# A change to a kernel

A Trainium2 kernel in Tile. Each change is traced through the code before it is run; then its result is given, and at the end why.

## The inputs

From the reference program:

~~~python
D_MODEL = 1024
BATCH = 1
SEQ = 256
DEPTH = 1
D_MIX = D_MODEL
ATTN_HEADS = 8
HEAD_DIM = 64
D_ATTN = ATTN_HEADS * HEAD_DIM
CONV_GROUPS = 8
D_CONV = D_MIX - D_ATTN
CONV_WIDTH = 3
IDX_HEADS = 8
IDX_DIM = 64
MAX_TOPK = 256
Q_BLOCK = 128
PEER_HEADS = 8
PEER_KEYS = 128
PEER_EXPERTS = PEER_KEYS * PEER_KEYS
PEER_HALF = 128
PEER_QDIM = 2 * PEER_HALF
PEER_TOPK = 16
EPS = 1e-6
SPLITS = [D_ATTN, D_ATTN, D_ATTN, D_CONV, D_CONV, D_CONV, IDX_HEADS * IDX_DIM, IDX_DIM, IDX_HEADS]
D_IN = sum(SPLITS)
kernel_name = "hybrid_dsa_shortconv_peer_block"
_drawn_inputs = setup_inputs
def setup_inputs(seed: int = 0) -> dict:
    key = jax.random.key(seed)
    ks = jax.random.split(key, 20)
    f32 = jnp.float32
    nrm = lambda k, shape, s: jax.random.normal(k, shape, f32) * s
    return {
        "x": nrm(ks[0], (BATCH, SEQ, D_MODEL), 1.0),
        "c": nrm(ks[1], (BATCH, D_MODEL), 1.0),
        "norm1_w": 1.0 + nrm(ks[2], (D_MODEL,), 0.02),
        "norm2_w": 1.0 + nrm(ks[3], (D_MODEL,), 0.02),
        "w_ada": nrm(ks[4], (D_MODEL, 6 * D_MODEL), D_MODEL ** -0.5),
        "b_ada": nrm(ks[5], (6 * D_MODEL,), 0.02),
        "w_in": nrm(ks[6], (D_MODEL, D_IN), D_MODEL ** -0.5),
        "q_norm_w": 1.0 + nrm(ks[7], (HEAD_DIM,), 0.02),
        "k_norm_w": 1.0 + nrm(ks[8], (HEAD_DIM,), 0.02),
        "conv_w": nrm(ks[9], (CONV_WIDTH, D_CONV), CONV_WIDTH ** -0.5),
        "conv_b": nrm(ks[10], (D_CONV,), 0.01),
        "attn_out_norm_w": 1.0 + nrm(ks[11], (D_ATTN,), 0.02),
        "conv_out_norm_w": 1.0 + nrm(ks[12], (D_CONV,), 0.02),
        "w_out": nrm(ks[13], (D_MIX, D_MODEL), D_MIX ** -0.5),
        "peer_wq": nrm(ks[14], (D_MODEL, PEER_HEADS * PEER_QDIM), D_MODEL ** -0.5),
        "peer_subkeys": nrm(ks[15], (PEER_HEADS, 2, PEER_KEYS, PEER_HALF), PEER_HALF ** -0.5),
        "peer_u": nrm(ks[16], (PEER_EXPERTS, D_MODEL), D_MODEL ** -0.5),
        "peer_v": nrm(ks[17], (PEER_EXPERTS, D_MODEL), PEER_HEADS ** -0.5),
    }
def setup_inputs(seed=0):
    import zlib
    import numpy as np
    out = dict(_drawn_inputs(seed))
    spreads = {}
    factors = {'norm2_w': 10.736,
     'q_norm_w': 8.0,
     'k_norm_w': 8.0,
     'conv_b': 8.0,
     'attn_out_norm_w': 12.183,
     'conv_out_norm_w': 13.36}
    for name, (base, spread) in spreads.items():
        noise = np.random.default_rng([zlib.crc32(name.encode()), seed]).standard_normal(out[name].shape)
        drawn = base * np.exp(spread * noise) if base else spread * noise
        out[name] = __import__('jax').numpy.asarray(drawn.astype(out[name].dtype))
    for name, factor in factors.items():
        out[name] = (out[name] * factor).astype(out[name].dtype)
    return out
~~~

## The kernel

This version passes the check below.

~~~python
from contextlib import ExitStack
import numpy as np
import concourse.bass as bass
import concourse.tile as tile
from concourse import mybir
F32 = mybir.dt.float32
F32R = mybir.dt.float32r
I32 = mybir.dt.int32
U32 = mybir.dt.uint32
AF = mybir.ActivationFunctionType
OP = mybir.AluOpType
AX = mybir.AxisListType
PSUM = bass.MemoryType.PSUM
D = 1024
L = 256
KD = D // 128
NT = L // 128
H = 8
HD = 64
EPS = 1e-6
NEG = -3.4028234663852886e38
HID = -1.0e30
IDX_TOPK = 64
IDX_SCALE = (64 ** -0.5) * (8 ** -0.5)
ATT_SCALE = HD ** -0.5
NJ = 128
PAIRS = [16 // (a + 1) for a in range(16)]
NC2 = sum(PAIRS)
GT = 4
AHEAD = 2
NF = 8
FULL = (6, 9, 12, 15, 20)
ADA_AFTER = {4: 2, **{n: 1 for n in range(23) if n != 4}}
MIX = [("c", 0), ("c", 1), ("c", 2), ("v", 0), ("v", 1), ("c", 3)]
STARTS = (0, 6, 7)
LATE = 6
PACE = {}
WARM = (20, 18)
BUDGET1 = 1.4
BUDGET = 1.38
J0 = 64
def layout(a):
    o = {}
    o["x"] = a["x"][0]
    o["ct"] = a["c"][0].reshape(KD, 128).T
    o["c_row"] = a["c"].reshape(1, D)
    w_ada = a["w_ada"].reshape(KD, 128, 6, D)
    o["w_gate"] = w_ada.transpose(2, 0, 1, 3)[[2, 5]]
    w_mod = a["w_ada"].reshape(D, 6, KD, 128).transpose(1, 2, 3, 0)
    o["w_mod"] = w_mod[[1, 0, 4, 3]]
    b_ada = a["b_ada"].reshape(6, D)
    o["b_gate"] = b_ada[[2, 5]]
    cols = [b_ada[1], b_ada[0], b_ada[4], b_ada[3], a["norm1_w"], a["norm2_w"]]
    o["cols"] = np.stack(cols).reshape(6, KD, 128).transpose(2, 0, 1)
    w = a["w_in"].reshape(KD, 128, -1)
    q, k, v, cb, cc, cx, iq = (w[:, :, i * 512:(i + 1) * 512] for i in range(7))
    ik = w[:, :, 3584:3648]
    iw = w[:, :, 3648:3656]
    def stat(z):
        n = z.shape[2] // 128
        return z.reshape(KD, 128, n, 128).transpose(2, 1, 0, 3)
    first = np.concatenate([stat(np.concatenate([ik] + [iw] * 8, axis=2)), stat(iq), stat(q)])
    o["w_first"] = first[:NF].transpose(2, 1, 0, 3)
    o["w_q3"] = first[NF:]
    o["w_c"] = np.stack([stat(cc), stat(cx), stat(cb)], axis=1)
    kv = np.stack([k, v])
    o["w_kv"] = kv.reshape(2, 2, 4, 128, 2, 256).transpose(0, 4, 1, 3, 2, 5)
    o["aow"] = a["attn_out_norm_w"].reshape(1, 512)
    o["qk_w"] = np.stack([np.tile(a["q_norm_w"], 2), np.tile(a["k_norm_w"], 2)], axis=1)
    o["conv"] = np.stack([a["conv_w"][0], a["conv_w"][1], a["conv_w"][2], a["conv_b"],
                          a["conv_out_norm_w"]]).reshape(5, 4, 128).transpose(2, 1, 0)
    o["w_out"] = a["w_out"].reshape(KD, 128, D)
    o["wq"] = stat(a["peer_wq"].reshape(KD, 128, 2048))
    o["sk"] = a["peer_subkeys"].reshape(16, 128, 128).transpose(2, 0, 1)
    o["pu"] = a["peer_u"].reshape(128, 128, KD, 128).transpose(1, 3, 2, 0)
    o["pv"] = a["peer_v"].reshape(128, 128, D).transpose(1, 0, 2)
    return {n: np.ascontiguousarray(z) for n, z in o.items()}
def flat(ap):
    return ap.rearrange("p a b -> p (a b)")
def body(tc, i, out):
    nc = tc.nc
    ctx = ExitStack()
    def pool(name, bufs=1, **kw):
        return ctx.enter_context(tc.tile_pool(name=name, bufs=bufs, **kw))
    keep = pool("keep")
    raws = pool("raws", 3)
    his = pool("his", 3)
    los = pool("los", 3)
    p_acc = pool("p_acc", 4, space=PSUM)
    p_mm = pool("p_mm", 2, space=PSUM)
    p_g = pool("p_g", 2, space=PSUM)
    raw_pools = [raws]
    turn = [0]
    count = [-1]
    def load(src):
        turn[0] += 1
        raw = raw_pools[turn[0] % len(raw_pools)].tile([128, D], F32, name="raw")
        nc.sync.dma_start(out=raw, in_=src)
        return raw
    def split(hi, lo, src):
        nc.scalar.copy(hi, src)
        nc.vector.tensor_tensor(lo, src, hi.bitcast(F32), op=OP.subtract)
    def mm3(ps, a, b, first, last):
        nc.tensor.matmul(ps, a[0], b[0], start=first, stop=False)
        nc.tensor.matmul(ps, a[0], b[1], start=False, stop=False)
        nc.tensor.matmul(ps, a[1], b[0], start=False, stop=last)
    def warm(n):
        ps = p_g.tile([128, 128], F32, name="pg")
        for _ in range(n):
            nc.tensor.matmul(ps, ones, ones, start=True, stop=True)
    queue = []
    loaded = []
    ahead = []
    def pump(depth):
        while queue and len(loaded) < depth:
            src, use = queue.pop(0)
            loaded.append((load(src), use))
    def advance():
        pump(1)
        raw, use = loaded.pop(0)
        if use is not None:
            use(raw)
            return
        count[0] += 1
        if count[0] in FULL:
            ahead.append((raw,))
            return
        hi = his.tile([128, D], F32R, name="hi")
        lo = los.tile([128, D], F32R, name="lo")
        split(hi, lo, raw)
        ahead.append((hi, lo))
    def fill(n=AHEAD, depth=1):
        while (queue or loaded) and len(ahead) < n:
            pump(depth)
            advance()
        pump(depth)
    def take():
        fill(1)
        return ahead.pop(0)
    ct = keep.tile([128, KD], F32, name="ct")
    nc.sync.dma_start(out=ct, in_=i["ct"])
    ones = keep.tile([128, 128], F32, name="ones")
    nc.vector.memset(ones, 1.0)
    iota = keep.tile([128, 128], F32, name="iota")
    nc.gpsimd.iota(iota, pattern=[[1, 128]], base=0, channel_multiplier=0,
                   allow_small_or_imprecise_dtypes=True)
    ident = keep.tile([128, 128], F32, name="ident")
    nc.gpsimd.affine_select(out=ident, in_=ones, pattern=[[-1, 128]], compare_op=OP.is_equal,
                            fill=0.0, base=0, channel_multiplier=1)
    eps = keep.tile([128, 1], F32, name="eps")
    nc.vector.memset(eps, EPS)
    sc = keep.tile([128, KD], F32, name="sc")
    xs = keep.tile([128, NT, D], F32, name="xs")
    gate2 = keep.tile([128, D], F32, name="gate2")
    h2h = keep.tile([128, KD, L], F32R, name="h2h")
    h2l = keep.tile([128, KD, L], F32R, name="h2l")
    p1 = ExitStack()
    p1.enter_context(tc.manual_schedule())
    def pool1(name, bufs=1, **kw):
        return p1.enter_context(tc.tile_pool(name=name, bufs=bufs, **kw))
    raws1 = pool1("raws1", 3)
    a1 = pool1("a1")
    wk = pool1("wk", 2)
    w1 = pool1("w1")
    raw_pools.append(raws1)
    def rstd(dst, ssq, n):
        nc.scalar.activation(out=dst, in_=ssq, func=AF.Sqrt, scale=1.0 / n, bias=eps)
        nc.vector.reciprocal(dst, dst)
    cr = a1.tile([128, D], F32, name="cr")
    nc.sync.dma_start(out=cr, in_=i["c_row"].broadcast_to([128, D]))
    nc.scalar.activation(out=cr, in_=cr, func=AF.Silu)
    nc.scalar.activation(out=sc, in_=ct, func=AF.Silu)
    for tb in range(NT):
        nc.sync.dma_start(out=xs[:, tb], in_=i["x"][tb * 128:(tb + 1) * 128])
    cols = a1.tile([128, 6, KD], F32, name="cols")
    nc.gpsimd.dma_start(out=cols, in_=i["cols"])
    gate1 = a1.tile([128, D], F32, name="gate1")
    nc.gpsimd.memset(gate1, 0.0)
    nc.gpsimd.dma_start(out=gate1[0:1], in_=i["b_gate"][0:1])
    qkw2 = a1.tile([128, 2], F32, name="qkw2")
    nc.gpsimd.dma_start(out=qkw2, in_=i["qk_w"])
    cw = a1.tile([128, 4, 5], F32, name="cw")
    nc.gpsimd.dma_start(out=cw, in_=i["conv"])
    aow = a1.tile([128, 512], F32, name="aow")
    nc.gpsimd.dma_start(out=aow, in_=i["aow"].broadcast_to([128, 512]))
    mc = a1.tile([128, 4, KD], F32, name="mc")
    def mod_col(m, k):
        def use(raw):
            nc.vector.tensor_tensor_reduce(out=raw, in0=raw, in1=cr, scale=1.0, scalar=0.0,
                                           op0=OP.mult, op1=OP.add, accum_out=mc[:, m, k:k + 1])
        return use
    def add_row(acc, k):
        def use(raw):
            nc.vector.scalar_tensor_tensor(acc, raw, sc[:, k:k + 1], acc, op0=OP.mult, op1=OP.add)
        return use
    def ready_cols(m, s):
        nc.vector.scalar_tensor_tensor(mc[:, m, s], mc[:, m, s], 1.0, cols[:, m, s], op0=OP.add, op1=OP.add)
        nc.vector.tensor_tensor(mc[:, m, s], mc[:, m, s], cols[:, 4 + m // 2, s], op=OP.mult)
        nc.vector.tensor_tensor(mc[:, m + 1, s], mc[:, m + 1, s], cols[:, m + 1, s], op=OP.add)
    side = []
    xr = a1.tile([128, NT], F32, name="xr")
    ss2 = a1.tile([128, NT, 2], F32, name="ss2")
    h1 = [a1.tile([128, KD, L], F32R, name=n) for n in ("h1h", "h1l")]
    hT = a1.tile([128, KD, L], F32, name="hT")
    def normed(tb):
        nc.vector.tensor_tensor(xr[:, tb:tb + 1], ss2[:, tb, 0:1], ss2[:, tb, 1:2], op=OP.add)
        rstd(xr[:, tb:tb + 1], xr[:, tb:tb + 1], D)
        dg = wk.tile([128, 128], F32, name="dg")
        nc.vector.tensor_scalar(dg, ident, xr[:, tb:tb + 1], None, op0=OP.mult)
        return dg
    def sumsq(tb, g):
        s = slice(g * 512, (g + 1) * 512)
        jk = wk.tile([128, 512], F32, name="jk")
        nc.scalar.activation(out=jk, in_=xs[:, tb, s], func=AF.Square, accum_out=ss2[:, tb, g:g + 1])
    def transposed(pt, tb, g, dg):
        for k in range(4):
            c = (g * 4 + k) * 128
            nc.tensor.matmul(pt[:, k], xs[:, tb, c:c + 128], dg, start=True, stop=True)
    pf = [p_acc.tile([128, 2, L], F32, name="acc") for _ in range(NF // 2)]
    def low(k):
        nc.vector.tensor_tensor(h1[1][:, k], hT[:, k], h1[0][:, k].bitcast(F32), op=OP.subtract)
    def chunk(k):
        def use(raw):
            ready_cols(0, slice(k, k + 1))
            v = hT[:, k]
            nc.scalar.activation(out=v, in_=v, func=AF.Identity, scale=mc[:, 0, k:k + 1], bias=mc[:, 1, k:k + 1])
            nc.scalar.copy(h1[0][:, k], v)
            for n in range(NF):
                nc.tensor.matmul(pf[n // 2][:, n % 2], raw[:, n * 128:n * 128 + 128], v,
                                 start=k == 0 and n % 2 == 0, stop=k == KD - 1 and n % 2 == 1)
            if k:
                low(k - 1)
        return use
    W = [(i["w_kv"][0, u, kh].rearrange("p k c -> p (k c)"), None) for u in range(2) for kh in range(2)]
    W += [(i["w_q3"][0].rearrange("p k c -> p (k c)"), None)]
    for z, n in MIX:
        if z == "c":
            W += [(i["w_c"][n, z].rearrange("p k c -> p (k c)"), None) for z in range(3)]
        else:
            W += [(i["w_kv"][1, n, kh].rearrange("p k c -> p (k c)"), None) for kh in range(2)]
    W += [(i["w_out"][n], None) for n in range(KD)]
    W += [(i["wq"][hp].rearrange("p k c -> p (k c)"), None) for hp in range(16)]
    W += [(i["pu"][j].rearrange("p k c -> p (k c)"), None) for j in range(NJ)]
    ada = [(i["w_gate"][0, k], add_row(gate1, k)) for k in range(KD)]
    ada += [(i["w_mod"][m, k], mod_col(m, k)) for m in (2, 3) for k in range(KD)]
    for k in range(KD):
        queue.append((i["w_mod"][0, k], mod_col(0, k)))
        queue.append((i["w_mod"][1, k], mod_col(1, k)))
        queue.append((i["w_first"][k].rearrange("p n c -> p (n c)"), chunk(k)))
    for n, w in enumerate(W):
        queue.append(w)
        for _ in range(ADA_AFTER.get(n, 0)):
            queue.append(ada.pop(0))
    assert not ada
    for j in range(NJ):
        if j >= 16 and j % 8 == 0 and j < 80:
            k = (j - 16) // 8
            queue.append((i["w_gate"][1, k], add_row(gate2, k)))
        queue.append((i["pv"][j], None))
    pump(6)
    for tb in range(NT):
        for g in range(2):
            sumsq(tb, g)
    advance()
    dgs = [normed(tb) for tb in range(NT)]
    for tb in range(NT):
        for g in range(2):
            pt = p_mm.tile([128, 4, 128], F32, name="mm")
            transposed(pt, tb, g, dgs[tb])
            nc.scalar.copy(hT[:, g * 4:g * 4 + 4, tb * 128:tb * 128 + 128], pt)
    for n in range(1, 3 * KD):
        pump(6)
        advance()
    low(KD - 1)
    fill(AHEAD, 6)
    wa = pool1("wa", 2)
    a2 = pool1("a2")
    iqT = a1.tile([128, 4, L], F32, name="iqT")
    ikT = a1.tile([128, L], F32, name="ikT")
    iwT = a1.tile([128, L], F32, name="iwT")
    iwt = a1.tile([128, NT, 8], F32, name="iwt")
    kn = a1.tile([128, NT, 512], F32, name="kn")
    vt = a1.tile([128, NT, 512], F32, name="vt")
    kT = a1.tile([128, 4, L], F32, name="kT")
    qT = a1.tile([128, 4, L], F32, name="qT")
    ssk = a1.tile([128, NT, H], F32, name="ssk")
    rk = a1.tile([128, NT, H], F32, name="rk")
    rq = a1.tile([128, NT, H], F32, name="rq")
    qkw = a1.tile([128, 1], F32, name="qkw")
    nc.vector.tensor_scalar(qkw, qkw2[:, 0:1], qkw2[:, 1:2], ATT_SCALE, op0=OP.mult, op1=OP.mult)
    blk = a1.tile([128, 2], F32, name="blk")
    nc.vector.memset(blk, 0.0)
    nc.vector.memset(blk[0:64, 0:1], 1.0)
    nc.vector.memset(blk[64:128, 1:2], 1.0)
    ymh = a1.tile([128, KD, L], F32R, name="ymh")
    yml = a1.tile([128, KD, L], F32R, name="yml")
    yc = a1.tile([128, 4, L], F32, name="yc")
    rc = a1.tile([128, L], F32, name="rc")
    ysq = kn.rearrange("p t (n c) -> p (t n) c", c=L)
    SS = [128 * (tb + 1) for tb in range(NT)]
    TS = [slice(tb * 128, tb * 128 + 128) for tb in range(NT)]
    isc = [a1.tile([128, SS[tb]], F32, name=f"isc{tb}") for tb in range(NT)]
    mb = [a1.tile([128, SS[tb]], F32, name=f"mb{tb}") for tb in range(NT)]
    state = {}
    done = set()
    def four(k):
        pp = (p_g, p_mm)[(k // 2) % 2]
        return pp, ("pg", "mm")[(k // 2) % 2]
    def indexer():
        ps = p_mm.tile([128, NT, 8], F32, name="mm")
        for tb in range(NT):
            nc.tensor.matmul(ps[:, tb], iwT[64:72, TS[tb]], ident[64:72, 64:72], start=True, stop=True)
        nc.vector.tensor_scalar(iwt, ps, IDX_SCALE, None, op0=OP.mult)
        yield 1
        prev = []
        for hp in range(5):
            cur = []
            if hp < 4:
                n = 0
                for h in (2 * hp, 2 * hp + 1):
                    for tb in range(NT):
                        p = slice((h % 2) * 64, (h % 2) * 64 + 64)
                        pp, tag = four(n)
                        n += 1
                        sp = pp.tile([128, SS[tb]], F32, name=tag)
                        nc.tensor.matmul(sp, iqT[p, hp, TS[tb]], ikT[p, :SS[tb]], start=True, stop=True)
                        cur.append((h, tb, sp))
            nxt = []
            for h, tb, sp in cur:
                rl = wk.tile([128, SS[tb]], F32, name=f"rl{tb}")
                nc.scalar.activation(out=rl, in_=sp, func=AF.Relu)
                nxt.append((h, tb, rl))
            for h, tb, rl in prev:
                if h == 0:
                    nc.vector.tensor_scalar(isc[tb], rl, iwt[:, tb, h:h + 1], None, op0=OP.mult)
                else:
                    nc.vector.scalar_tensor_tensor(isc[tb], rl, iwt[:, tb, h:h + 1], isc[tb],
                                                   op0=OP.mult, op1=OP.add)
            prev = nxt
            yield 1
        for tb in range(NT):
            nc.gpsimd.affine_select(out=isc[tb], in_=isc[tb], pattern=[[-1, SS[tb]]], compare_op=OP.is_ge,
                                    fill=NEG, base=tb * 128, channel_multiplier=1)
        yield 1
        mx = [a1.tile([128, 8], F32, name=f"mx{tb}") for tb in range(NT)]
        work = [a1.tile([128, SS[tb]], F32, name=f"work{tb}") for tb in range(NT)]
        cur = isc
        for r in range(IDX_TOPK // 8):
            for tb in range(NT):
                nc.vector.max(out=mx[tb], in_=cur[tb])
            for tb in range(NT):
                nc.vector.match_replace(out=work[tb], in_to_replace=mx[tb], in_values=cur[tb], imm_value=NEG)
            cur = work
            if r % 3:
                yield 1
        for tb in range(NT):
            nc.vector.tensor_tensor(mb[tb], work[tb], isc[tb], op=OP.is_equal)
        for tb in range(NT):
            nc.vector.tensor_scalar(mb[tb], mb[tb], HID, None, op0=OP.mult)
        state["mask"] = True
        yield 1
    def knorm():
        rstd(rk, ssk, HD)
        for tb in range(NT):
            kv = kn[:, tb].rearrange("p (h d) -> p h d", d=64)
            nc.vector.tensor_tensor(kv, kv, rk[:, tb, :, None].to_broadcast([128, H, HD]), op=OP.mult)
        yield 1
        for tb in range(NT):
            pt = p_mm.tile([128, 4, 128], F32, name="mm")
            for n in range(4):
                nc.tensor.transpose(pt[:, n], kn[:, tb, n * 128:n * 128 + 128], ident)
            nc.scalar.activation(out=kT[:, :, TS[tb]], in_=pt, func=AF.Copy, scale=qkw)
        state["k"] = True
        yield 1
    sq4 = vt.rearrange("p t (n c) -> p (t n) c", c=L)
    def qnorm():
        pq = p_mm.tile([128, NT, H], F32, name="mm")
        for n in range(4):
            for tb in range(NT):
                nc.tensor.matmul(pq[:, tb, 2 * n:2 * n + 2], sq4[:, n, TS[tb]], blk, start=True, stop=True)
        rstd(rq, pq, HD)
        yield 1
    mxs = a1.tile([128, NT, H], F32, name="mxs")
    rs = a1.tile([128, NT, H], F32, name="rs")
    ssa = a1.tile([128, NT], F32, name="ssa")
    ra = a1.tile([128, NT], F32, name="ra")
    nm = a1.tile([128, NT, H], F32, name="nm")
    yas = {}
    def attend(tb):
        S, t = SS[tb], TS[tb]
        ml = a2.tile([128, H, S], F32, name=f"ml{tb}")
        for g in range(2):
            for n in range(4):
                h = g * 4 + n
                p = slice((h % 2) * 64, (h % 2) * 64 + 64)
                pp, tag = four(n)
                sp = pp.tile([128, S], F32, name=tag)
                nc.tensor.matmul(sp, qT[p, h // 2, t], kT[p, h // 2, :S], start=True, stop=True)
                nc.vector.tensor_tensor_reduce(out=ml[:, h], in0=sp, in1=mb[tb], scale=1.0, scalar=NEG,
                                               op0=OP.add, op1=OP.max, accum_out=mxs[:, tb, h:h + 1])
            yield 1
        nc.vector.scalar_tensor_tensor(nm[:, tb], mxs[:, tb], -1.0, rq[:, tb], op0=OP.mult, op1=OP.mult)
        for h in range(H):
            nc.scalar.activation(out=ml[:, h], in_=ml[:, h], func=AF.Exp, scale=rq[:, tb, h:h + 1],
                                 bias=nm[:, tb, h:h + 1], accum_out=rs[:, tb, h:h + 1])
            if h % 2:
                yield 1
        nc.vector.reciprocal(rs[:, tb], rs[:, tb])
        pts = []
        for g in range(2):
            for sb in range(tb + 1):
                pt = p_mm.tile([128, 4, 128], F32, name="mm")
                for n in range(4):
                    nc.tensor.transpose(pt[:, n], ml[:, g * 4 + n, sb * 128:sb * 128 + 128], ident)
                sT = wa.tile([128, 4, 128], F32, name=f"sT{tb}{sb}")
                nc.scalar.copy(sT, pt)
                pts.append(sT)
            yield 1
        while not state.get("v"):
            yield 1
        po = p_g.tile([128, H, HD], F32, name="pg")
        for h in range(H):
            for sb in range(tb + 1):
                nc.tensor.matmul(po[:, h], pts[(h // 4) * (tb + 1) + sb][:, h % 4],
                                 vt[:, sb, h * 64:h * 64 + 64], start=sb == 0, stop=sb == tb)
        ya = wa.tile([128, H, HD], F32, name="ya")
        nc.vector.tensor_tensor(ya, po, rs[:, tb, :, None].to_broadcast([128, H, HD]), op=OP.mult)
        yield 1
        sq = wk.tile([128, 512], F32, name="sq")
        nc.scalar.activation(out=sq, in_=flat(ya), func=AF.Square, accum_out=ssa[:, tb:tb + 1])
        yas[tb] = ya
        yield 1
    def attend_out():
        rstd(ra, ssa, 512)
        for tb in range(NT):
            nc.vector.scalar_tensor_tensor(flat(yas[tb]), flat(yas[tb]), ra[:, tb:tb + 1], aow,
                                           op0=OP.mult, op1=OP.mult)
        yield 1
        for tb in range(NT):
            pt = p_mm.tile([128, 4, 128], F32, name="mm")
            for n in range(4):
                nc.tensor.transpose(pt[:, n], flat(yas[tb])[:, n * 128:n * 128 + 128], ident)
            split(ymh[:, 0:4, TS[tb]], yml[:, 0:4, TS[tb]], pt)
        done.add(0)
        yield 1
    def conv_out():
        pss = p_mm.tile([128, L], F32, name="mm")
        for n in range(4):
            nc.tensor.matmul(pss, ones, ysq[:, n], start=n == 0, stop=n == 3)
        yield 1
        nc.scalar.activation(out=rc, in_=pss, func=AF.Sqrt, scale=1.0 / 512, bias=eps)
        nc.vector.reciprocal(rc, rc)
        yield 1
        for n in range(4):
            y = yc[:, n]
            nc.vector.tensor_tensor(y, y, rc, op=OP.mult)
            nc.scalar.activation(out=ymh[:, 4 + n], in_=y, func=AF.Copy, scale=cw[:, n, 4:5])
            if n % 2:
                yield 1
        for n in range(4):
            nc.vector.scalar_tensor_tensor(yml[:, 4 + n], yc[:, n], cw[:, n, 4:5], ymh[:, 4 + n].bitcast(F32),
                                           op0=OP.mult, op1=OP.subtract)
        done.add(1)
        yield 1
    def ev_copy(dst):
        def f(ps):
            nc.scalar.copy(dst, ps[0])
        return f
    def ev_ik(ps):
        nc.scalar.copy(ikT[0:64], ps[0][0:64])
        nc.scalar.copy(ikT[64:128], ps[0][0:64])
        nc.scalar.copy(iwT[64:72], ps[0][64:72])
    def ev_k(u):
        def f(ps):
            for tb in range(NT):
                dst = kn[:, tb, u * 256:u * 256 + 256]
                nc.scalar.copy(dst, ps[tb])
                sq = wk.tile([128, 4, 64], F32, name="sq")
                nc.scalar.activation(out=flat(sq), in_=dst, func=AF.Square)
                nc.vector.tensor_reduce(out=ssk[:, tb, u * 4:u * 4 + 4], in_=sq, axis=AX.X, op=OP.add)
        return f
    def ev_v(u):
        def f(ps):
            for tb in range(NT):
                nc.scalar.copy(vt[:, tb, u * 256:u * 256 + 256], ps[tb])
            state["v"] = u == 1
        return f
    def ev_q(n):
        def f(ps):
            nc.scalar.copy(qT[:, n], ps[0])
            nc.scalar.activation(out=sq4[:, n], in_=ps[0], func=AF.Square)
        return f
    def ev_cc(n):
        def f(ps):
            state["cc"] = wk.tile([128, L], F32, name="cc")
            nc.scalar.copy(state["cc"], ps[0])
            state["up"] = wk.tile([128, L + 2], F32, name="up")
            nc.gpsimd.memset(state["up"][:, 0:2], 0.0)
        return f
    def ev_cx(n):
        def f(ps):
            up = state["up"]
            nc.vector.tensor_tensor(up[:, 2:], ps[0], state["cc"], op=OP.mult)
            y = yc[:, n]
            nc.vector.tensor_scalar(y, up[:, 0:L], cw[:, n, 0:1], cw[:, n, 3:4], op0=OP.mult, op1=OP.add)
            for j in range(1, 3):
                nc.vector.scalar_tensor_tensor(y, up[:, j:j + L], cw[:, n, j:j + 1], y, op0=OP.mult, op1=OP.add)
        return f
    def ev_cb(n):
        def f(ps):
            y = yc[:, n]
            nc.vector.tensor_tensor(y, ps[0], y, op=OP.mult)
            nc.scalar.activation(out=ysq[:, n], in_=y, func=AF.Square)
        return f
    def mm_T(ps, w, half):
        for k in range(half * 4, half * 4 + 4):
            s = slice(k * 128, k * 128 + 128)
            if len(w) == 1:
                nc.tensor.matmul(ps[0], w[0][:, s], hT[:, k], start=k == 0, stop=k == KD - 1)
                continue
            mm3(ps[0], (w[0][:, s], w[1][:, s]), (h1[0][:, k], h1[1][:, k]), k == 0, k == KD - 1)
    def mm_kv(kh):
        def f(ps, w, half):
            for k4 in range(half * 2, half * 2 + 2):
                k = kh * 4 + k4
                s = slice(k4 * 256, k4 * 256 + 256)
                for tb in range(NT):
                    if len(w) == 1:
                        nc.tensor.matmul(ps[tb], hT[:, k, TS[tb]], w[0][:, s], start=k == 0, stop=k == KD - 1)
                        continue
                    mm3(ps[tb], (h1[0][:, k, TS[tb]], h1[1][:, k, TS[tb]]), (w[0][:, s], w[1][:, s]),
                        k == 0, k == KD - 1)
        return f
    evs = [ev_ik] + [ev_copy(iqT[:, n]) for n in range(4)] + [ev_q(n) for n in range(NF - 5)]
    for n in range(NF):
        evs[n]([pf[n // 2][:, n % 2]])
    jobs = []
    for u in range(2):
        jobs += [(mm_kv(0), 2, None), (mm_kv(1), 0, ev_k(u))]
    jobs += [(mm_T, 1, ev_q(n)) for n in range(NF - 5, 4)]
    for z, n in MIX:
        if z == "c":
            jobs += [(mm_T, 1, ev_cc(n)), (mm_T, 1, ev_cx(n)), (mm_T, 1, ev_cb(n))]
        else:
            jobs += [(mm_kv(0), 2, None), (mm_kv(1), 0, ev_v(n))]
    starts = dict(zip(STARTS, (indexer(), knorm(), qnorm())))
    pend = None
    ps = None
    mid = None
    late = {}
    def step(tb):
        if tb in late and next(late[tb], 0) == 0:
            late.pop(tb)
    def work(times=1):
        if len(yas) == NT and not late:
            side.append(attend_out())
            yas[NT] = None
        for z in list(side):
            for _ in range(times):
                if next(z, 0) == 0:
                    side.remove(z)
                    break
    for n, (mm, banks, ev) in enumerate(jobs):
        if n in starts:
            side.append(starts[n])
        if n >= LATE and state.get("k") and state.pop("mask", False):
            late[0], late[1] = attend(0), attend(1)
        w = take()
        fill(AHEAD, 6)
        if banks:
            ps = [p_acc.tile([128, 256], F32, name="acc") for _ in range(banks)]
        mm(ps, w, 0)
        step(0)
        mm(ps, w, 1)
        if pend is not None:
            pend()
        pend = (lambda ev=ev, ps=ps: ev(ps)) if ev is not None else None
        step(1)
        work(PACE.get(n, 1))
    pend()
    side.append(conv_out())
    def row_done(acc):
        for n in range(2):
            s = slice(n * 512, (n + 1) * 512)
            ps = p_mm.tile([128, 512], F32, name="mm")
            nc.tensor.matmul(ps, ones, acc[:, s], start=True, stop=True)
            nc.scalar.copy(acc[:, s], ps)
    po = [[p_acc.tile([128, 512], F32, name="acc") for _ in range(2)] for _ in range(NT)]
    def out_proj(n, tb, w, ds=(0, 1)):
        k = n
        t = TS[tb]
        for d in ds:
            s = slice(d * 512, d * 512 + 512)
            mm3(po[tb][d], (ymh[:, k, t], yml[:, k, t]), (w[0][:, s], w[1][:, s]), n == 0, n == KD - 1)
    ws = {}
    for n in range(KD):
        ws[n] = take()
        fill(min(AHEAD, KD - 1 - n), 6)
        while n // 4 not in done:
            for tb in range(NT):
                step(tb)
            work()
        if n < KD - 2:
            for tb in range(NT):
                out_proj(n, tb, ws[n])
                step(tb)
        if n == 0:
            row_done(gate1)
        work()
    def after(tb):
        for d in range(2):
            s = slice(d * 512, d * 512 + 512)
            tmp = wa.tile([128, 512], F32, name="tmp", tag="ya")
            nc.vector.tensor_tensor(tmp, po[tb][d], gate1[:, s], op=OP.mult)
            nc.vector.tensor_tensor(xs[:, tb, s], xs[:, tb, s], tmp, op=OP.add)
            sumsq(tb, d)
    while side:
        work()
    ready_cols(2, slice(0, KD))
    nc.gpsimd.memset(gate2, 0.0)
    nc.gpsimd.dma_start(out=gate2[0:1], in_=i["b_gate"][1:2])
    def second(tb, dg):
        vs = []
        pts = []
        for g in range(2):
            pt = (p_mm, p_g)[g].tile([128, 4, 128], F32, name=("mm", "pg")[g])
            transposed(pt, tb, g, dg)
            pts.append(pt)
        for g in (1, 0):
            v = wa.tile([128, 4, 128], F32, name="v", tag="sT00")
            for z in range(4):
                k = g * 4 + z
                if g:
                    nc.scalar.activation(out=v[:, z], in_=pts[g][:, z], func=AF.Identity,
                                         scale=mc[:, 2, k:k + 1], bias=mc[:, 3, k:k + 1])
                else:
                    nc.vector.tensor_scalar(v[:, z], pts[g][:, z], mc[:, 2, k:k + 1], mc[:, 3, k:k + 1],
                                            op0=OP.mult, op1=OP.add)
            vs.append((g, v))
        yield 1
        for g, v in reversed(vs):
            s = (slice(None), slice(g * 4, g * 4 + 4), TS[tb])
            split(h2h[s], h2l[s], v)
        yield 1
    for tb in range(NT):
        for d in range(2):
            for n in range(KD - 2, KD):
                out_proj(n, tb, ws[n], (d,))
        after(tb)
        if tb == 0:
            gens = [second(0, normed(0))]
    next(gens[0])
    warm(WARM[0])
    gens.append(second(1, normed(1)))
    next(gens[0])
    next(gens[1])
    warm(WARM[1])
    next(gens[1])
    raw_pools.pop()
    fill(AHEAD)
    p1.close()
    B0 = pool("B0").tile([128, NJ // 2, L], F32, name="B0")
    tr = pool("tr")
    gw = pool("gw", 2)
    Ti = tr.tile([128, L], F32, name="Ti")
    Tj = tr.tile([128, L], F32, name="Tj")
    Tg = tr.tile([128, L], F32, name="Tg")
    p2 = ExitStack()
    r1 = p2.enter_context(tc.tile_pool(name="r1", bufs=1))
    r2 = p2.enter_context(tc.tile_pool(name="r2", bufs=2))
    def retrieve():
        skT = r1.tile([128, 16, 128], F32, name="skT")
        nc.scalar.dma_start(out=skT, in_=i["sk"])
        v16 = [r1.tile([128, 16, 16], F32, name=f"v16{tb}") for tb in range(NT)]
        x16 = [r1.tile([128, 16, 16], U32, name=f"x16{tb}") for tb in range(NT)]
        def top16(items, tag):
            ws = []
            for c, v, x in items:
                nc.vector.max(out=v[:, 0:8], in_=c)
            yield 0.4
            for c, v, x in items:
                nc.vector.max_index(out=x[:, 0:8], in_max=v[:, 0:8], in_values=c)
            yield 0.4
            for n, (c, v, x) in enumerate(items):
                w = r2.tile([128, c.shape[-1]], F32, name=f"{tag}{n}")
                nc.vector.match_replace(out=w, in_to_replace=v[:, 0:8], in_values=c, imm_value=NEG)
                ws.append(w)
            yield 0.4
            for w, (c, v, x) in zip(ws, items):
                nc.vector.max(out=v[:, 8:16], in_=w)
            yield 0.4
            for w, (c, v, x) in zip(ws, items):
                nc.vector.max_index(out=x[:, 8:16], in_max=v[:, 8:16], in_values=w)
            yield 0.4
        def stage1(hp, sg):
            return top16([(sg[:, tb], v16[tb][:, hp], x16[tb][:, hp]) for tb in range(NT)], "wv")
        def ready():
            while todo:
                yield from stage1(*todo.pop(0))
        def scores(hp, pqT):
            ps = p_acc.tile([128, NT, 128], F32, name="acc")
            for tb in range(NT):
                nc.tensor.matmul(ps[:, tb], pqT[:, tb * 128:tb * 128 + 128], skT[:, hp], start=True, stop=True)
            sg = r2.tile([128, NT, 128], F32, name="sg", bufs=10)
            nc.scalar.copy(sg, ps)
            todo.append((hp, sg))
        todo = []
        prev = None
        cur = iter(())
        left = 0.0
        for hp in range(16):
            w = take()
            fill()
            ps = p_mm.tile([128, L], F32, name="mm")
            for k in range(KD):
                s = slice(k * 128, k * 128 + 128)
                mm3(ps, (w[0][:, s], w[1][:, s]), (h2h[:, k], h2l[:, k]), k == 0, k == KD - 1)
                if k == 6 and prev is not None:
                    scores(hp - 1, prev)
            prev = r2.tile([128, L], F32, name="pqT")
            nc.scalar.copy(prev, ps)
            if hp > 2:
                left += BUDGET1
            while left > 0:
                z = next(cur, None)
                if z is None:
                    if not todo:
                        break
                    cur = stage1(*todo.pop(0))
                else:
                    left -= z
        scores(15, prev)
        yield 0
        yield from cur
        yield from ready()
        TB = range(NT)
        vv = [v16[tb].rearrange("p (h z) k -> p h z k", z=2) for tb in TB]
        xf = [r1.tile([128, 16, 16], F32, name=f"xf{tb}") for tb in TB]
        xv = [z.rearrange("p (h z) k -> p h z k", z=2) for z in xf]
        for tb in TB:
            nc.vector.tensor_copy(xf[tb], x16[tb])
        for tb in TB:
            nc.vector.tensor_scalar(xv[tb][:, :, 0], xv[tb][:, :, 0], 128.0, None, op0=OP.mult)
        yield 1.2
        cv = [r1.tile([128, H, NC2], F32, name=f"cv{tb}") for tb in TB]
        ce = [r1.tile([128, H, NC2], F32, name=f"ce{tb}") for tb in TB]
        o = 0
        a = 0
        while a < 16:
            nb = PAIRS[a]
            na = 1
            while a + na < 16 and PAIRS[a + na] == nb:
                na += 1
            for tb in TB:
                for c, s in ((cv[tb], vv[tb]), (ce[tb], xv[tb])):
                    dst = c[:, :, o:o + na * nb]
                    if nb == 1:
                        in0 = s[:, :, 0, a:a + na]
                        in1 = s[:, :, 1, 0:1].to_broadcast([128, H, na])
                    elif na == 1:
                        in0 = s[:, :, 0, a:a + 1].to_broadcast([128, H, nb])
                        in1 = s[:, :, 1, 0:nb]
                    else:
                        dst = dst.rearrange("p h (a b) -> p h a b", b=nb)
                        in0 = s[:, :, 0, a:a + na, None].to_broadcast([128, H, na, nb])
                        in1 = s[:, :, 1, None, 0:nb].to_broadcast([128, H, na, nb])
                    nc.vector.tensor_tensor(dst, in0, in1, op=OP.add)
            o += na * nb
            a += na
            yield 0.5
        tv = [r1.tile([128, H, 16], F32, name=f"tv{tb}") for tb in TB]
        tx = [r1.tile([128, H, 16], U32, name=f"tx{tb}") for tb in TB]
        for h in range(H):
            yield from top16([(cv[tb][:, h], tv[tb][:, h], tx[tb][:, h]) for tb in TB], "wc")
        tf = [r1.tile([128, H, 16], F32, name=f"tf{tb}") for tb in TB]
        gg = [r1.tile([128, H, 16], F32, name=f"gg{tb}") for tb in TB]
        gs = [r1.tile([128, H], F32, name=f"gs{tb}") for tb in TB]
        ef = [r1.tile([128, H, 16], F32, name=f"ef{tb}") for tb in TB]
        for tb in TB:
            nc.vector.tensor_copy(tf[tb], tx[tb])
            nc.vector.tensor_tensor(gg[tb], tv[tb], tv[tb][:, :, 0:1].to_broadcast([128, H, 16]), op=OP.subtract)
            nc.scalar.activation(out=flat(gg[tb]), in_=flat(gg[tb]), func=AF.Exp)
        yield 0.6
        for tb in TB:
            for h in range(H):
                for k in range(16):
                    ju = r2.tile([128, NC2], F32, name="ju")
                    nc.vector.scalar_tensor_tensor(ju, iota[:, :NC2], tf[tb][:, h, k:k + 1], ce[tb][:, h],
                                                   op0=OP.is_equal, op1=OP.mult,
                                                   accum_out=ef[tb][:, h, k:k + 1])
                    if k % 2:
                        yield 0.37
            nc.vector.tensor_reduce(out=gs[tb], in_=gg[tb], axis=AX.X, op=OP.add)
            nc.vector.reciprocal(gs[tb], gs[tb])
            nc.vector.tensor_tensor(gg[tb], gg[tb], gs[tb][:, :, None].to_broadcast([128, H, 16]), op=OP.mult)
            ei = r1.tile([128, 128], I32, name="ei")
            nc.vector.tensor_copy(ei, flat(ef[tb]))
            yield 0.8
            ih = r1.tile([128, 128], I32, name="ih")
            nc.vector.tensor_scalar(ih, ei, 7, None, op0=OP.arith_shift_right)
            nc.vector.tensor_scalar(ei, ei, 127, None, op0=OP.bitwise_and)
            fi = r1.tile([128, 2, 128], F32, name="fi")
            nc.vector.tensor_copy(fi[:, 0], ih)
            nc.vector.tensor_copy(fi[:, 1], ei)
            pt = p_acc.tile([128, 3, 128], F32, name="acc")
            nc.tensor.transpose(pt[:, 0], fi[:, 0], ident)
            nc.tensor.transpose(pt[:, 1], fi[:, 1], ident)
            nc.tensor.transpose(pt[:, 2], flat(gg[tb]), ident)
            t = slice(tb * 128, tb * 128 + 128)
            nc.scalar.mul(Ti[:, t], pt[:, 0], -1.0)
            nc.scalar.copy(Tj[:, t], pt[:, 1])
            nc.scalar.copy(Tg[:, t], pt[:, 2])
            yield 0.6
    B1 = None
    def Bj(j):
        return B0[:, j] if j < NJ // 2 else B1[:, j - NJ // 2]
    def u_tile(j, done):
        w = take()
        fill()
        ps = p_mm.tile([128, L], F32, name="mm")
        for k in range(KD):
            s = slice(k * 128, k * 128 + 128)
            mm3(ps, (w[0][:, s], w[1][:, s]), (h2h[:, k], h2l[:, k]), k == 0, k == KD - 1)
        b = Bj(j)
        if done < L:
            nc.scalar.activation(out=b[:, done:], in_=ps[:, done:], func=AF.Gelu_apprx_tanh)
        if done > 0:
            ge = gw.tile([128, L], F32, name="ge")
            nc.scalar.activation(out=ge[:, :done], in_=ps[:, :done], func=AF.Gelu_apprx_tanh)
            nc.vector.tensor_tensor(b[:, :done], b[:, :done], ge[:, :done], op=OP.mult)
    def g_tile(g, j):
        ps = p_g.tile([128, GT, 128], F32, name="pg")
        oi = gw.tile([128, GT, 128], F32, name="oi")
        oj = gw.tile([128, GT, 128], F32, name="oj")
        for n in range(GT):
            t = g * GT + n
            nc.scalar.activation(out=oi[:, n], in_=iota, func=AF.Square, bias=Ti[:, t:t + 1])
            nc.vector.tensor_scalar(oj[:, n], iota, Tj[:, t:t + 1], Tg[:, t:t + 1],
                                    op0=OP.is_equal, op1=OP.mult)
        nc.scalar.activation(out=oi, in_=oi, func=AF.Relu, scale=-4.0, bias=1.0)
        for n in range(GT):
            nc.tensor.matmul(ps[:, n], oi[:, n], oj[:, n], start=True, stop=True)
        t = slice(g * GT, g * GT + GT)
        hb = NJ // 2
        pv = ps.rearrange("p t j -> p j t")
        for B, j0 in ((B0, 0), (B1, hb)):
            m = min(max(j - j0, 0), hb)
            if m:
                nc.vector.tensor_tensor(B[:, :m, t], pv[:, j0:j0 + m], B[:, :m, t], op=OP.mult)
            if m < hb:
                nc.scalar.copy(B[:, m:, t], pv[:, j0 + m:j0 + hb])
    order = ExitStack()
    order.enter_context(tc.manual_schedule(engines={mybir.EngineType.DVE}))
    gen = retrieve()
    next(gen)
    left = 0.0
    for j in range(J0):
        u_tile(j, 0)
        left += BUDGET
        while left > 0:
            left -= next(gen, 99.0)
    for _ in gen:
        pass
    p2.close()
    order.close()
    B1 = pool("B1").tile([128, NJ // 2, L], F32, name="B1")
    for s in range(NJ - J0):
        g = s
        if g < L // GT:
            g_tile(g, J0 + s)
        u_tile(J0 + s, min(GT * (g + 1), L))
    po = [[p_acc.tile([128, 512], F32, name="acc") for _ in range(2)] for _ in range(NT)]
    def v_tile(j, tb, d, wh, wl, v, c=slice(0, 512)):
        t = slice(tb * 128, tb * 128 + 128)
        s = slice(d * 512 + c.start, d * 512 + c.stop)
        mm3(po[tb][d][:, c], (wh[:, t], wl[:, t]), (v[0][:, s], v[1][:, s]), j == 0, j == NJ - 1)
    def finish(tb, d, c):
        s = slice(d * 512 + c.start, d * 512 + c.stop)
        tmp = raws.tile([128, D], F32, name="raw")[:, c]
        nc.vector.tensor_tensor(tmp, po[tb][d][:, c], gate2[:, s], op=OP.mult)
        nc.vector.tensor_tensor(tmp, xs[:, tb, s], tmp, op=OP.add)
        nc.sync.dma_start(out=out[tb * 128:tb * 128 + 128, s], in_=tmp)
    last = []
    for j in range(NJ):
        v = take()
        fill(min(AHEAD, NJ - 1 - j))
        wh = gw.tile([128, L], F32R, name="wh", tag="oi")
        wl = gw.tile([128, L], F32R, name="wl", tag="oj")
        split(wh, wl, Bj(j))
        if j >= NJ - 2:
            last.append((j, wh, wl, v))
            continue
        for tb in range(NT):
            for d in range(2):
                v_tile(j, tb, d, wh, wl, v)
        if j == 96:
            row_done(gate2)
    for tb in range(NT):
        for d in range(2):
            parts = 1
            for n in range(parts):
                c = slice(n * 512 // parts, (n + 1) * 512 // parts)
                for j, wh, wl, v in last:
                    v_tile(j, tb, d, wh, wl, v, c)
                finish(tb, d, c)
    ctx.close()
def kernel(**inputs):
    import concourse.bacc as bacc
    from concourse.bass_utils import run_bass_kernel_spmd
    nc = bacc.Bacc("TRN2", target_bir_lowering=False, num_devices=1)
    arrays, ins = {}, {}
    for name, a in layout({n: np.asarray(z) for n, z in inputs.items()}).items():
        arrays[f"in_{name}_dram"] = a
        ins[name] = nc.dram_tensor(f"in_{name}_dram", a.shape, mybir.dt.from_np(a.dtype),
                                   kind="ExternalInput").ap()
    out = nc.dram_tensor("out_0_dram", (L, D), F32, kind="ExternalOutput").ap()
    with tile.TileContext(nc) as tc:
        body(tc, ins, out)
    r = run_bass_kernel_spmd(nc, [arrays], core_ids=[0])
    return r.results[0]["out_0_dram"].reshape(1, L, D)
~~~

## The check

Each version is built for the chip and then run in the instruction-level simulator with its race detector on. The run must end, and the outputs must be finite and agree with the reference within bounds. A version can fail by a data race, a semaphore race, a deadlock, NaN or inf, wrong values, a read of memory that it has not written, or a refusal by the build. The simulator fills memory that was never written with NaN and refuses most reads of bytes that still belong to an earlier tile. Tile gives a tile its slot at its first write; tiles of one tag take their slots in the order in which the code first writes them, while other ready work may be reordered; a deadlock over slots is found when the kernel is built. The race detector takes semaphore waits and drains, with what follows from them, as order. Queue order serves between TensorE's matmuls and transposes, except in the row-tile case below; on another engine it does not order a compute instruction's write after an earlier compute instruction's read, whatever the distance. It also counts as data races, when nothing orders them, two engines on one PSUM bank and 32-partition quadrant, reads included; two matmuls from different row tiles of one tiling mode into one bank and quadrant; and two Pool instructions in which different Q7 cores both read or both write the same 16 partitions, the cores being counted from each operand's start partition. A wait on an engine's compute instruction covers its earlier compute instructions. Most reads of SBUF or PSUM bytes last written under another tensor's name are refused, padding included.

## Change 1, to the kernel above

~~~diff
--- before.py
+++ after.py
@@ -29,9 +29,10 @@
 GT = 4
 AHEAD = 2
 NF = 8
-FULL = (6, 9, 12, 15, 20)
+FULL = (6, 9, 12, 15)
+KO = (4, 5, 6, 7, 0, 1, 2, 3)
 ADA_AFTER = {4: 2, **{n: 1 for n in range(23) if n != 4}}
-MIX = [("c", 0), ("c", 1), ("c", 2), ("v", 0), ("v", 1), ("c", 3)]
+MIX = [("c", 0), ("c", 1), ("c", 2), ("c", 3), ("v", 0), ("v", 1)]
 STARTS = (0, 6, 7)
 LATE = 6
 PACE = {}
@@ -161,17 +162,22 @@
     raws1 = pool1("raws1", 3)
     a1 = pool1("a1")
     wk = pool1("wk", 2)
-    w1 = pool1("w1")
-    raw_pools.append(raws1)
+    p0 = ExitStack()
+    raws0 = p0.enter_context(tc.tile_pool(name="raws0", bufs=3))
+    raw_pools += [raws1, raws0]
     def rstd(dst, ssq, n):
         nc.scalar.activation(out=dst, in_=ssq, func=AF.Sqrt, scale=1.0 / n, bias=eps)
         nc.vector.reciprocal(dst, dst)
     cr = a1.tile([128, D], F32, name="cr")
-    nc.sync.dma_start(out=cr, in_=i["c_row"].broadcast_to([128, D]))
-    nc.scalar.activation(out=cr, in_=cr, func=AF.Silu)
-    nc.scalar.activation(out=sc, in_=ct, func=AF.Silu)
+    nc.scalar.dma_start(out=cr[0:1], in_=i["c_row"])
     for tb in range(NT):
         nc.sync.dma_start(out=xs[:, tb], in_=i["x"][tb * 128:(tb + 1) * 128])
+    nc.scalar.activation(out=sc, in_=ct, func=AF.Silu)
+    crs = [p_g.tile([128, 512], F32, name="pg") for _ in range(2)]
+    for g in range(2):
+        nc.tensor.matmul(crs[g], ones[0:1], cr[0:1, g * 512:g * 512 + 512], start=True, stop=True)
+    for g in range(2):
+        nc.scalar.activation(out=cr[:, g * 512:g * 512 + 512], in_=crs[g], func=AF.Silu)
     cols = a1.tile([128, 6, KD], F32, name="cols")
     nc.gpsimd.dma_start(out=cols, in_=i["cols"])
     gate1 = a1.tile([128, D], F32, name="gate1")
@@ -189,6 +195,16 @@
             nc.vector.tensor_tensor_reduce(out=raw, in0=raw, in1=cr, scale=1.0, scalar=0.0,
                                            op0=OP.mult, op1=OP.add, accum_out=mc[:, m, k:k + 1])
         return use
+    def mod_col_late(m, k):
+        def use(raw):
+            nc.gpsimd.tensor_tensor(raw, raw, cr, op=OP.mult)
+            nc.scalar.activation(out=raw, in_=raw, func=AF.Copy, accum_out=mc[:, m, k:k + 1])
+        return use
+    def add_row_late(acc, k):
+        def use(raw):
+            nc.gpsimd.tensor_scalar(raw, raw, sc[:, k:k + 1], None, op0=OP.mult)
+            nc.gpsimd.tensor_tensor(acc, acc, raw, op=OP.add)
+        return use
     def add_row(acc, k):
         def use(raw):
             nc.vector.scalar_tensor_tensor(acc, raw, sc[:, k:k + 1], acc, op0=OP.mult, op1=OP.add)
@@ -204,13 +220,15 @@
     hT = a1.tile([128, KD, L], F32, name="hT")
     def normed(tb):
         nc.vector.tensor_tensor(xr[:, tb:tb + 1], ss2[:, tb, 0:1], ss2[:, tb, 1:2], op=OP.add)
+        return diagonal(tb)
+    def diagonal(tb):
         rstd(xr[:, tb:tb + 1], xr[:, tb:tb + 1], D)
         dg = wk.tile([128, 128], F32, name="dg")
         nc.vector.tensor_scalar(dg, ident, xr[:, tb:tb + 1], None, op0=OP.mult)
         return dg
     def sumsq(tb, g):
         s = slice(g * 512, (g + 1) * 512)
-        jk = wk.tile([128, 512], F32, name="jk")
+        jk = wk.tile([128, D], F32, name="jk")[:, s]
         nc.scalar.activation(out=jk, in_=xs[:, tb, s], func=AF.Square, accum_out=ss2[:, tb, g:g + 1])
     def transposed(pt, tb, g, dg):
         for k in range(4):
@@ -238,11 +256,11 @@
             W += [(i["w_c"][n, z].rearrange("p k c -> p (k c)"), None) for z in range(3)]
         else:
             W += [(i["w_kv"][1, n, kh].rearrange("p k c -> p (k c)"), None) for kh in range(2)]
-    W += [(i["w_out"][n], None) for n in range(KD)]
+    W += [(i["w_out"][k], None) for k in KO]
     W += [(i["wq"][hp].rearrange("p k c -> p (k c)"), None) for hp in range(16)]
     W += [(i["pu"][j].rearrange("p k c -> p (k c)"), None) for j in range(NJ)]
-    ada = [(i["w_gate"][0, k], add_row(gate1, k)) for k in range(KD)]
-    ada += [(i["w_mod"][m, k], mod_col(m, k)) for m in (2, 3) for k in range(KD)]
+    ada = [(i["w_gate"][0, k], add_row_late(gate1, k)) for k in range(KD)]
+    ada += [(i["w_mod"][m, k], mod_col_late(m, k)) for m in (2, 3) for k in range(KD)]
     for k in range(KD):
         queue.append((i["w_mod"][0, k], mod_col(0, k)))
         queue.append((i["w_mod"][1, k], mod_col(1, k)))
@@ -257,20 +275,25 @@
             k = (j - 16) // 8
             queue.append((i["w_gate"][1, k], add_row(gate2, k)))
         queue.append((i["pv"][j], None))
-    pump(6)
+    pump(9)
+    dgs = []
+    for tb in range(NT):
+        jk = wk.tile([128, D], F32, name="jk")
+        nc.vector.tensor_tensor_reduce(out=jk, in0=xs[:, tb], in1=xs[:, tb], scale=1.0, scalar=0.0,
+                                       op0=OP.mult, op1=OP.add, accum_out=xr[:, tb:tb + 1])
+        dgs.append(diagonal(tb))
     for tb in range(NT):
         for g in range(2):
-            sumsq(tb, g)
-    advance()
-    dgs = [normed(tb) for tb in range(NT)]
-    for tb in range(NT):
-        for g in range(2):
-            pt = p_mm.tile([128, 4, 128], F32, name="mm")
+            pp, tag = ((p_mm, "mm"), (p_g, "pg"))[tb]
+            pt = pp.tile([128, 4, 128], F32, name=tag)
             transposed(pt, tb, g, dgs[tb])
             nc.scalar.copy(hT[:, g * 4:g * 4 + 4, tb * 128:tb * 128 + 128], pt)
-    for n in range(1, 3 * KD):
-        pump(6)
+    for n in range(3 * KD):
+        pump(9 if n < 2 * KD else 6)
         advance()
+        if n == 2 * KD:
+            raw_pools.pop()
+    p0.close()
     low(KD - 1)
     fill(AHEAD, 6)
     wa = pool1("wa", 2)
@@ -575,10 +598,11 @@
         if pend is not None:
             pend()
         pend = (lambda ev=ev, ps=ps: ev(ps)) if ev is not None else None
+        if n == 4 + 3 * 4 + 2:
+            side.append(conv_out())
         step(1)
         work(PACE.get(n, 1))
     pend()
-    side.append(conv_out())
     def row_done(acc):
         for n in range(2):
             s = slice(n * 512, (n + 1) * 512)
@@ -587,7 +611,7 @@
             nc.scalar.copy(acc[:, s], ps)
     po = [[p_acc.tile([128, 512], F32, name="acc") for _ in range(2)] for _ in range(NT)]
     def out_proj(n, tb, w, ds=(0, 1)):
-        k = n
+        k = KO[n]
         t = TS[tb]
         for d in ds:
             s = slice(d * 512, d * 512 + 512)
@@ -596,7 +620,7 @@
     for n in range(KD):
         ws[n] = take()
         fill(min(AHEAD, KD - 1 - n), 6)
-        while n // 4 not in done:
+        while KO[n] // 4 not in done:
             for tb in range(NT):
                 step(tb)
             work()
~~~

### Trace

1. Hunks in order.
 - Constants: `FULL` loses 20, `KO` is new, `MIX` puts c3 before v0 and v1.
 - Pools: `w1` goes; `raws0` (3 × 4096 B) opens on `p0`.
 - `cr`: one row by DMA, then two K=1 matmuls into tag `pg`, then Silu.
 - `mod_col_late` and `add_row_late`: Pool and ScalarE work on `raw`, `mc`, `gate1`.
 - `normed` is split into `diagonal`; `jk` in `wk` grows from `[128, 512]` to `[128, D]`.
 - `w_out` is loaded in `KO` order; `ada` uses the late forms.
 - Opening: `pump(9)`, VectorE sums of squares into `xr`, transposes in `mm` and `pg`, a raw pool popped at n = 16, `p0.close()`.
 - `conv_out` joins `side` at job 18; `out_proj` takes `k = KO[n]`; the wait is on `KO[n] // 4`.

2. Constants. Jobs 0-3 are k, 4 is q3, 5-7 c0, 8-10 c1, 11-13 c2, 14-16 c3, 17-18 v0, 19-20 v1. That gives 21 jobs, and `W` has the same 21 entries before `w_out`. FULL entries 6, 9, 12 and 15 go to `mm_T`, which has a `len(w) == 1` branch. Entry 20 is now split, which `mm_kv` handles through `mm3`.

3. `cr`. Who writes row 0 before the matmul? `nc.scalar.dma_start(out=cr[0:1], ...)` does, and `ones[0:1]` is set by the earlier memset. Both operands start at partition 0, and 512 fp32 outputs fill one bank each. Silu reads `crs[g]` and overwrites `cr`, row 0 included, after the matmul read it; Tile tracks that as a write after read. All 128 rows are then written, so `mod_col` reads complete data.

4. Late helpers. Are the Pool operands legal? `raw`, `cr`, `sc` and `acc` are all SBUF, so the Trainium skill's rule that GpSimd cannot touch PSUM is not met. Each core keeps to its own 16 partitions. `gate1` is memset and row 0 loaded by gpsimd before the first add. `activation(... accum_out=mc[:, m, k:k+1])` sums the product along the row, the same value as the fused form. There are 24 `ada` entries: 22 values of n give one and n = 4 gives two, so `assert not ada` holds.

5. Sums of squares. `accum_out=xr[:, tb:tb+1]` is written before `diagonal(tb)` scales it by 1/D. The second phase still calls `normed`, which forms `xr` from `ss2`, and `after` writes both halves through `sumsq`. The values agree.

6. Raw pools. Can a `raws0` tile be read after `p0.close()`? At n = 15 the queue is pumped to 9 and one is consumed, leaving 8. At n = 16 `pump(6)` adds none, one is consumed, 7 are left, and `raws0` is popped. Trips 17 through 23 are seven advances and consume exactly those. Later loads use `raws` and `raws1` only. The close comes after every use.

7. Transposes. tb = 0 uses two `mm` tiles and tb = 1 two `pg` tiles. The `crs` tiles are released by the Silus, which precede in ScalarE order. Chunk 0 needs `hT[:, 0]` complete, and the four copies are issued before the first `advance()`.

8. `conv_out` earlier. `ev_cb(3)` belongs to job 16 and runs as `pend()` in job 17; `conv_out` joins in job 18, so all four `ysq` and `yc` slices are written. `ysq` aliases `kn`, whose transposes are issued by `knorm` in job 7, before `ev_cb(0)` in job 8.

9. Does the early `pss` block the `mm` tag? The indexer sets the mask at its 13th call, job 12, so both `attend` generators start in job 13. Calls 1 and 2 fall in jobs 13 and 14, the exponentials in 15 through 18, and the g = 0 transposes in job 19. `pss` is written in job 18 and read in the work call of job 19, with three `mm` tiles between. With two slots, `pss` holds one and each `pt` can reuse the other once its `nc.scalar.copy(sT, pt)`, issued directly after it, has run. Tile allocates from a free pool, so the three tiles pass through the second slot. Only strict rotation would form a cycle, and nothing printed says that.

10. Output projection. `KO[0]` = 4 needs `done` to hold 1. `conv_out` makes calls 1, 2 and 3 in jobs 18, 19 and 20, and the while loop makes calls 4 and 5. `ev_v(1)` runs in the `pend()` after the loop, so `state["v"]` is true before the attend steps there. `KO[4]` = 0 needs `attend_out`, which `work()` appends once both `yas` exist and `late` is empty. Columns of `ymh` and rows of `w_out` use the same `KO[n]`; start and stop follow n.

11. Space, since `jk` grew by 2 × 2048 B. With everything of phase one open, bytes per partition, rounded to 32:
 - `keep`: ct 32, ones, iota and ident 1536, eps 32, sc 32, xs 8192, gate2 4096, h2h and h2l 16384: 30304.
 - `raws`, `his`, `los`, `raws1`: 4 × 12288 = 49152; running 79456.
 - `a1`, early: cr 4096, cols 192, gate1 4096, qkw2 32, cw 96, aow 2048, mc 128, xr 32, ss2 32, h1 pair 16384, hT 8192: 35328.
 - `a1`, later: iqT 4096, ikT and iwT 2048, iwt 64, kn, vt, kT and qT 16384, ssk, rk and rq 192, qkw 32, blk 32, ymh and yml 16384, yc 4096, rc 1024, isc, mb and work 4608, mx 64, mxs, rs and nm 192, ssa and ra 64: 49280. `a1` is 84608; running 164064.
 - `wk`: dg 512, jk 4096, rl0 512, rl1 1024, sq 2048, cc 1024, up 1056 = 10272, times 2 = 20544; running 184608.
 - `wa`: ya, sT00, sT10, sT11 of 2048, times 2 = 16384; running 200992.
 - `a2`: ml0 4096, ml1 8192; total 213280.

12. Against the limit: the Trainium skill's SBUF page gives 224 KiB less 16 KiB of DMA scratch, about 208 KiB, which is 212992 B. The total is 288 B over. Without the 32-byte rounding, 256 B drop out, and the sum is 213024, still 32 B over. Before the change it was 209184 and fitted. Does `raws0` add to it? No: `p0.close()` precedes `wa` and `a2`, and 12288 is less than their 28672.

13. Does the removal of `w1` give space back? No tile was ever made in it. Does the later part bound the limit? keep 30304, three rings 36864, B0 65536, tr 3072, gw 10240 and B1 65536 give 211552, which is known to fit and agrees with a limit of 212992.

14. Weighing. Values, aliases, pool close and data order all close. The slot question of step 9 closes on the free pool, with some risk. The space sum passes the limit narrowly but under both countings, and it is met first, at the build. The uncertainty is the exact usable size, stated as approximate. The forecast is that the build will refuse for lack of SBUF when `wa` and `a2` are placed beside the larger `jk`.

Verdict before the run: the build refuses it (chance of passing: 35 in 100).

### Result

The version was refused by the build.

~~~text
ValueError: Not enough space for pool "a2" with 12 kb per partition, max_allocated=0 in MemoryType.SB. There was 11.5625 kb per partition left
  Pool allocated at kernel.py:161
  line 942, in kernel: body(tc, ins, out)
  line 930, in body: ctx.close()
~~~

## Trying a fix

Steps 11 and 12 found this: "a2" needs 12 KiB for `ml0` and `ml1`, and 11.5625 KiB is left, so 448 B are missing rather than step 12's 288. The two wider `jk` slots take 4096 B; a repair needs other scratch for the opening squares.

~~~diff
--- before.py
+++ after.py
@@ -229,5 +229,5 @@
     def sumsq(tb, g):
         s = slice(g * 512, (g + 1) * 512)
-        jk = wk.tile([128, D], F32, name="jk")[:, s]
+        jk = wk.tile([128, 512], F32, name="jk")
         nc.scalar.activation(out=jk, in_=xs[:, tb, s], func=AF.Square, accum_out=ss2[:, tb, g:g + 1])
     def transposed(pt, tb, g, dg):
@@ -279,5 +279,5 @@
     dgs = []
     for tb in range(NT):
-        jk = wk.tile([128, D], F32, name="jk")
+        jk = flat(hT[:, tb * 4:tb * 4 + 4])
         nc.vector.tensor_tensor_reduce(out=jk, in0=xs[:, tb], in1=xs[:, tb], scale=1.0, scalar=0.0,
                                        op0=OP.mult, op1=OP.add, accum_out=xr[:, tb:tb + 1])
~~~

`jk` returns to 2 × 2048 B, so 15936 B are left for the 12288 B of "a2", 3648 B to spare. The opening squares go to `hT`, 1024 elements per `tb`; the four transposed copies overwrite all of it before `chunk` reads, and Tile orders those writes. The new write-after-write adds no cycle, since VectorE's sums wait on no copy. The remaining risk is a fault the refusal hid, chiefly the `mm` slots of step 9. Chance of passing: 80 in 100.

The patched version passed the check.

The forecast held: the patched version was built and passed, though it was not run on a chip. The patch cures the fault and keeps every aim of the change. "The two wider `jk` slots take 4096 B" is false of their size: they take 8192 B, and 4096 B is the growth. "a repair needs other scratch for the opening squares" is too strict: squares taken in 512-column halves into `ss2`, with `normed` adding the halves, would also leave `jk` at 512 columns, though this was not tried. Neither hunk was tested alone. A pool opened on `p0` would be another place for the scratch.

## Why change 1 failed

The rule comes from the message: at the fullest point, all open pools together must fit in the partition. A tag costs its largest tile times its slots, so one wide `jk` sets the cost of both. Before the change the 512-column `jk` kept the printed tiles at 209184 B, and `p0.close()` keeps `raws0` out of the sum.

On a chip. The build refuses this version, so no program exists and nothing reaches a chip.

The trace in hindsight. The forecast was right, and steps 11 and 12 decided it: the enlarged `jk`, with `wa` and `a2` on top. The tile sum of 213280 B recounts correctly, pool by pool. Step 12 is false in "The total is 288 B over": the message gives 12288 − 11840 = 448 B. The trace took 208 KiB, which the Trainium skill's SBUF page states as approximate; the message with the trace's sum implies 212832 B, and the 160 B between the two are not accounted for here. Step 12's "still 32 B over" rests on that same assumed limit. Step 9 left a slot doubt on the `mm` tag and closed it on a free pool; the refusal does not test it, but the patched version has the same order there and was built and run.

To carry over. When a change enlarges the largest tile of a tag, multiply the growth by the tag's slots and add up, in bytes with padding, every pool open at the fullest point, including pools opened later. Where the total lies within a few hundred bytes of an approximate limit, treat the size of the overrun as uncertain.
